# A change to a kernel

A Trainium2 kernel in raw Bass. Each change is traced through the code before it is run; then its result is given, and at the end why.

## The inputs

From the reference program:

~~~python
D_MODEL = 1024
BATCH = 1
SEQ = 2048
DEPTH = 1
CHUNK = 64
N_MEM = 256
ROPE_THETA = 10000.0
EPS = 1e-6
NEG = -1e30
SWA_HEADS = 8
SWA_KV_HEADS = 2
SWA_GROUP = SWA_HEADS // SWA_KV_HEADS
SWA_HEAD_DIM = 64
SWA_WINDOW = 128
SWA_WIN_CHUNKS = SWA_WINDOW // CHUNK
MLA_HEADS = 4
MLA_Q_RANK = 192
MLA_KV_RANK = 128
MLA_NOPE_DIM = 64
MLA_ROPE_DIM = 32
MLA_QK_DIM = MLA_NOPE_DIM + MLA_ROPE_DIM
MLA_V_DIM = 64
MLA_QBLOCK = 128
MEM_HEADS = 4
MEM_HEAD_DIM = 64
COL_SWA_Q = SWA_HEADS * SWA_HEAD_DIM
COL_SWA_K = SWA_KV_HEADS * SWA_HEAD_DIM
COL_SWA_V = SWA_KV_HEADS * SWA_HEAD_DIM
COL_MLA_Q = MLA_Q_RANK
COL_MLA_KV = MLA_KV_RANK
COL_MLA_KR = MLA_ROPE_DIM
COL_MEM_Q = MEM_HEADS * MEM_HEAD_DIM
COL_SIZES = (COL_SWA_Q, COL_SWA_K, COL_SWA_V, COL_MLA_Q, COL_MLA_KV, COL_MLA_KR, COL_MEM_Q)
D_IN = sum(COL_SIZES)
SPLIT_POINTS = tuple(int(v) for v in np.cumsum(COL_SIZES)[:-1])
D_FF = 4 * D_MODEL
kernel_name = "hybrid_swa_mla_memxattn_block"
def setup_inputs(seed: int = 0) -> dict:
    key = jax.random.key(seed)
    ks = jax.random.split(key, 24)
    f32 = jnp.float32
    def w(k, shape, fan_in):
        return jax.random.normal(k, shape, f32) * (fan_in ** -0.5)
    def gain(k, shape):
        return 1.0 + 0.02 * jax.random.normal(k, shape, f32)
    L = DEPTH
    return {
        "x": jax.random.normal(ks[0], (BATCH, SEQ, D_MODEL), f32),
        "mem": jax.random.normal(ks[1], (BATCH, N_MEM, D_MODEL), f32),
        "g_attn": gain(ks[2], (L, D_MODEL)),
        "w_in": w(ks[3], (L, D_MODEL, D_IN), D_MODEL),
        "swa_q_norm": gain(ks[4], (L, SWA_HEAD_DIM)),
        "swa_k_norm": gain(ks[5], (L, SWA_HEAD_DIM)),
        "swa_sinks": 0.5 * jax.random.normal(ks[6], (L, SWA_HEADS), f32),
        "mla_q_a_norm": gain(ks[7], (L, MLA_Q_RANK)),
        "mla_w_uq": w(ks[8], (L, MLA_Q_RANK, MLA_HEADS * MLA_QK_DIM), MLA_Q_RANK),
        "mla_kv_a_norm": gain(ks[9], (L, MLA_KV_RANK)),
        "mla_w_ukv": w(ks[10], (L, MLA_KV_RANK, MLA_HEADS * (MLA_NOPE_DIM + MLA_V_DIM)), MLA_KV_RANK),
        "mla_q_norm": gain(ks[11], (L, MLA_QK_DIM)),
        "mla_k_norm": gain(ks[12], (L, MLA_QK_DIM)),
        "mem_norm": gain(ks[13], (L, D_MODEL)),
        "mem_w_kv": w(ks[14], (L, D_MODEL, 2 * MEM_HEADS * MEM_HEAD_DIM), D_MODEL),
        "mem_q_norm": gain(ks[15], (L, MEM_HEAD_DIM)),
        "mem_k_norm": gain(ks[16], (L, MEM_HEAD_DIM)),
        "w_o": w(ks[17], (L, MIX_WIDTH, D_MODEL), MIX_WIDTH),
        "g_ffn": gain(ks[18], (L, D_MODEL)),
        "w_ff1": w(ks[19], (L, D_MODEL, D_FF), D_MODEL),
        "w_ff2": w(ks[20], (L, D_FF, D_MODEL), D_FF),
    }
def setup_inputs(seed=0):
    import zlib
    import numpy as np
    out = dict(_drawn_inputs(seed))
    spreads = {}
    factors = {'g_attn': 8.0,
     'swa_q_norm': 8.0,
     'swa_k_norm': 8.0,
     'swa_sinks': 8.0,
     'mla_q_a_norm': 8.0,
     'mla_kv_a_norm': 8.0,
     'mla_q_norm': 8.0,
     'mla_k_norm': 8.0,
     'mem_norm': 8.0,
     'mem_q_norm': 8.0,
     'mem_k_norm': 8.0,
     'g_ffn': 9.482}
    for name, (base, spread) in spreads.items():
        noise = np.random.default_rng([zlib.crc32(name.encode()), seed]).standard_normal(out[name].shape)
        drawn = base * np.exp(spread * noise) if base else spread * noise
        out[name] = __import__('jax').numpy.asarray(drawn.astype(out[name].dtype))
    for name, factor in factors.items():
        out[name] = (out[name] * factor).astype(out[name].dtype)
    return out
~~~

## The kernel

This version passes the check below. Parts that the changes do not touch are left out, as marked.

~~~python
from contextlib import ExitStack
import numpy as np
import concourse.bass as bass
from concourse import mybir
ALU = mybir.AluOpType
ACT = mybir.ActivationFunctionType
AX = mybir.AxisListType
F32 = mybir.dt.float32
F32R = mybir.dt.float32r
P = 128
SEQ, DM, FF = 2048, 1024, 4096
NMEM = 256
KD = DM // P
NT = SEQ // P
CHUNK = 64
EPS = 1e-6
THETA = 10000.0
SH, SKV, SD = 8, 2, 64
# ... lines 19 to 30 left out
HP = SH // 2
# ... lines 32 to 54 left out
def wait(eng, sem, value, alone=True):
    if not isinstance(value, int) or value > 0:
        eng.wait_ge(sem, value)
    if alone and not isinstance(value, int) and eng.engine in ALONE:
        eng.sem_inc(ALONE[eng.engine], 1)
class Chain:
    def __init__(self, eng, sem, n, per_tile):
        self.eng, self.sem, self.n, self.per, self.k = eng, sem, n, per_tile, 0
    def add(self, ins):
        ins.then_inc(self.sem, 1)
        self.k += 1
# ... lines 66 to 91 left out
UQ = 512
# ... lines 93 to 98 left out
    def sb(name, shape):
        R[name] = nc.alloc_sbuf_tensor_at(f"a_{name}", shape, F32R, offset=R["at"])
        R["at"] += 4 * int(np.prod(shape[1:]))
# ... lines 102 to 151 left out
def early_visits(nc, ctx, A, S, R, x_at):
    def at(name, shape, off, dt=F32):
        return nc.alloc_sbuf_tensor_at(f"e_{name}", shape, dt, offset=off)
    sems = []
    def sem(name):
        sems.append(nc.alloc_semaphore(f"e_{name}"))
        return sems[-1]
    KB, HC = 1024, DM // 2
    w_at, m_at = R["at"], R["at"] + 32 * KB
    w_hi, w_lo = at("w_hi", [P, KD // 2, DM], w_at, F32R), at("w_lo", [P, KD // 2, DM], w_at + 16 * KB, F32R)
    m_hi = [at(f"m_hi{b}", [P, HP, P], m_at + 2 * KB * b, F32R) for b in range(2)]
    m_lo = [at(f"m_lo{b}", [P, HP, P], m_at + 4 * KB + 2 * KB * b, F32R) for b in range(2)]
    raw = [at(f"raw{k}", [P, DM], x_at + 4 * KB * k) for k in range(HP)]
    x2 = [at(f"x2{v}", [P, DM], x_at + 4 * KB * v) for v in range(NE)]
# ... lines 166 to 176 stand in the diff
        for k in range(HP):
            sp.dma_start(raw[k][:, :], A["w_o"][0, k * P:(k + 1) * P, :]).then_inc(raw_loaded[k], 16)
    def load_swa(sp, v):
        if v >= 2:
            m_split_wait(sp, v - 2)
# ... lines 182 to 193 left out
    def split_w_lo(eng, k, done):
        eng.wait_ge(w_hi_done, k + 1)
        eng.tensor_tensor(w_lo[:, k, :], raw[k][:, :], w_hi[:, k, :].bitcast(F32), ALU.subtract).then_inc(done, 1)
    def split_m_hi(ac, v):
# ... lines 198 to 200 left out
        ac.activation(m_hi[v % 2][:, :, :], swa[v % 2][:, :, :], ACT.Copy).then_inc(m_hi_done, 1)
    def split_m_lo(eng, v, done):
        eng.wait_ge(m_hi_done, v + 1)
        eng.tensor_tensor(m_lo[v % 2][:, :, :], swa[v % 2][:, :, :], m_hi[v % 2][:, :, :].bitcast(F32), ALU.subtract).then_inc(done, 1)
    def first_highs(pe, banks):
        m_split_wait(pe, 0)
        pe.wait_ge(w_hi_done, HP)
        for a in range(2):
            cols = slice(a * HC, (a + 1) * HC)
# ... lines 210 to 217 stand in the diff
                if k == HP - 1:
                    ins.then_inc(y_made, 1)
    def half(pe, bank, v, a):
        if a == 0:
            m_split_wait(pe, v)
        pe.wait_ge(added, 2 * v + a - 1)
        cols = slice(a * HC, (a + 1) * HC)
        for k in range(HP):
            ins = products(pe, bank, [(m_hi[v % 2][:, k, :], m_lo[v % 2][:, k, :], w_hi[:, k, cols], w_lo[:, k, cols])],
                           first=k == 0, last=k == HP - 1)
        ins.then_inc(y_made, 1)
    def add(dve, bank, v, a):
        dve.wait_ge(y_made, 2 * v + a + 1)
        dve.wait_ge(x_loaded[v], 16)
        part = x2[v][:, a * HC:(a + 1) * HC]
        dve.tensor_tensor(part, bank, part, ALU.add).then_inc(added, 1)
    def all_stored(eng):
# ... lines 235 to 242 stand in the diff
    KVW = 2 * MH * MD
    def over(name, shape, offset, dt=F32):
        return nc.alloc_sbuf_tensor_at("m_" + name, shape, dt, offset=offset)
    KB = 1024
# ... lines 247 to 258 left out
    half, junk = sb("m_half", [P, 8]), at["junk"]
    pT, pM, pK = banks
# ... lines 261 to 274 left out
    def sync(sp):
# ... lines 276 to 280 left out
        for i in range(2):
            ks = slice(i * KD // 2, (i + 1) * KD // 2)
            sp.dma_start(w_raw[:, ks, :], A["mem_w_kv"][0].rearrange("(k p) n -> p k n", p=P)[:, ks, :]).then_inc(w_loaded[i], 16)
# ... lines 284 to 303 left out
    def gpsimd_means(pool):
        for b in range(NMT):
            pool.wait_ge(squared, b + 1)
            pool.tensor_scalar(stat[b][:, 0:1], stat[b][:, 0:1], 1.0 / DM, EPS, ALU.mult, ALU.add).then_inc(averaged, 1)
            pool.wait_ge(averaged, b + 1)
            pool.tensor_tensor(stat[b][:, 0:1], stat[b][:, 0:1], half[:, 0:1], ALU.pow).then_inc(rms, 1)
        for b in range(NMT):
            pool.wait_ge(k_summed, b + 1)
            pool.tensor_scalar(stat[b][:, 4:8], stat[b][:, 4:8], 1.0 / MD, EPS, ALU.mult, ALU.add).then_inc(k_averaged, 1)
            pool.wait_ge(k_averaged, b + 1)
            pool.tensor_tensor(stat[b][:, 4:8], stat[b][:, 4:8], half[:, 0:4], ALU.pow).then_inc(k_rms, 1)
    def scalar(ac):
# ... lines 316 to 319 left out
        for k in range(KD):
            ac.wait_ge(w_loaded[k // (KD // 2)], 16)
            ac.activation(w_hi[:, k, :], w_raw[:, k, :], ACT.Copy, scale=g_mem[:, k:k + 1]).then_inc(w_hi_done, 1)
    def scalar_weights(ac, x_squared):
        ac.wait_ge(x_squared, 1)
        ac.wait_ge(g_col_loaded, 16)
        for k in range(KD):
            ac.wait_ge(in_loaded[k], 16)
            ac.activation(W["in_hi"][:, k, :], in_raw[:, k, :], ACT.Copy, scale=g_col[:, k:k + 1]).then_inc(in_hi_done, 1)
# ... lines 329 to 333 left out
        for b in range(NMT):
            ac.wait_ge(made, b + 1)
            ac.wait_ge(rms, NMT)
            ac.activation(kv[:, b, :], pM[b], ACT.Copy, scale=stat[b][:, 0:1]).then_inc(kept, 1)
# ... lines 338 to 345 left out
    def vector(dve):
# ... lines 347 to 349 left out
        for k in range(KD):
            dve.wait_ge(w_hi_done, k + 1)
            dve.scalar_tensor_tensor(out=w_lo[:, k, :], in0=w_raw[:, k, :], scalar=g_mem[:, k:k + 1],
                                     in1=w_hi[:, k, :].bitcast(F32), op0=ALU.mult, op1=ALU.subtract).then_inc(w_lo_done, 1)
    def vector_weights(dve):
        for k in range(KD):
            dve.wait_ge(in_hi_done, k + 1)
            dve.scalar_tensor_tensor(out=W["in_lo"][:, k, :], in0=in_raw[:, k, :], scalar=g_col[:, k:k + 1],
                                     in1=W["in_hi"][:, k, :].bitcast(F32), op0=ALU.mult, op1=ALU.subtract).then_inc(in_lo_done, 1)
        dve.wait_ge(k_gain_loaded, 32)
        dve.tensor_tensor(k_gain[:, 0, :], k_gain[:, 0, :], k_gain[:, 1, :], ALU.mult).then_inc(gain_made, 1)
# ... lines 361 to 370 left out
        for b in range(NMT):
            dve.wait_ge(k_rms, b + 1)
            dve.tensor_tensor(kn[b][:, :, :], kv[:, b, 0:MH * MD].rearrange("p (h d) -> p h d", d=MD),
                              over_width(stat[b][:, 4:8], MD), ALU.mult).then_inc(k_scaled, 1)
        dve.wait_ge(gain_made, 1)
        for b in range(NMT):
            dve.wait_ge(k_scaled, b + 1)
            dve.tensor_tensor(kn[b][:, :, :], kn[b][:, :, :], over_heads(k_gain[:, 0, :], MH), ALU.mult).then_inc(k_normed, 1)
# ... lines 379 to 415 left out
def front(nc, ctx, ident, A, S, W, R, X, E):
    SCALE = float(SD) ** -0.5
    KEYS = 2 * CHUNK
    NB8 = 2 * HP
    B_PE, R_PE, C_PE, D_PE = 3, 3, 2, 2
    N_ACT, N_POOL, N_DVE = 6, 3, 12
    H_ACT, H_DVE = 7, 5
    L_ACT, L_POOL, L_DVE = 4, 3, 10
    W_DVE, V_POOL = 6, 4
    sems = list(E["sems"])
    with ExitStack() as c:
        def sb(name, shape, dt=F32):
            return c.enter_context(nc.sbuf_tensor("p_" + name, shape, dt))
        def ps(name, shape):
            return c.enter_context(nc.psum_tensor("p_" + name, shape, F32))
        def sem(name):
            sems.append(nc.alloc_semaphore("p_" + name))
            return sems[-1]
# ... lines 434 to 487 left out
        kr = sb("kr", [P, 2, LR])
        stat_l = sb("stat_l", [P, 2, LH])
# ... lines 490 to 495 stand in the diff
                             for j in range(2)] for e, x in enumerate(("hi", "lo")))
        pP = [ps(f"pP{j}", [P, 512]) for j in range(2)]
        pG = ps("pG", [P, 1024])
        pB = ps("pB", [P, 512])
        pC = ps("pC", [P, 512])
        pD = ps("pD", [P, 1024])
        q_turned = [pG[e * SD:(e + 1) * SD, 0:HP * P].rearrange("d (k n q) -> d k n q", k=HP, n=2) for e in range(2)]
        turned_view = [p[:, :].rearrange("p (k q) -> p k q", q=P) for p in (pG, pD)]
        key_view = [pD[0:MD, b * 512:(b + 1) * 512].rearrange("d (h q) -> d h q", q=P) for b in range(2)]
        y_bank = [p[:, :] for p in pP]
        O = opening(nc, c, sb, sem, ident, A, S, W, x, X["loaded"], at, xT_hi[1], xT_lo[1],
                    (turned_view, (pB[:, :], pC[:, :]), key_view))
# ... lines 508 to 516 left out
        projected = sem("projected")
        n_act, n_pool, n_dve = sem("n_act"), sem("n_pool"), sem("n_dve")
# ... lines 519 to 523 left out
        l_turned, m_hi_done, m_lo_done = sem("l_turned"), sem("m_hi_done"), sem("m_lo_done")
        l_hi_done, l_lo_done = sem("l_hi_done"), sem("l_lo_done")
        lv_hi_done, lv_lo_done = sem("lv_hi_done"), sem("lv_lo_done")
        scored, w_dve, exp_done, scaled = sem("scored"), sem("w_dve"), sem("exp_done"), sem("scaled")
        p_turned, p_hi_done, p_lo_done = sem("p_turned"), sem("p_hi_done"), sem("p_lo_done")
        weighed, out_made = sem("weighed"), sem("out_made")
        m_stored, lv_stored, l_stored, mo_stored = (R["front_" + n] for n in ("m_stored", "lv_stored", "l_stored", "mo_stored"))
        def steps(eng, body, drain, prepare=None, between=None):
# ... lines 532 to 549 left out
        with nc.Block() as block:
            @block.sync
            def _(sp):
# ... lines 553 to 558 left out
                def load_tab_s(t):
                    wait(sp, n_dve, (t.n - 1) * N_DVE)
# ... lines 561 to 590 left out
                def store_m(t):
                    wait(sp, m_hi_done, t.n + 1)
# ... lines 593 to 601 left out
                def drain(ta, tb, tc):
                    sp.wait_ge(projected, NT * B_PE)
# ... lines 604 to 629 left out
                def body(i, s):
                    if s == NT - 1:
                        sp.wait_ge(x_turned, NT)
                        sp.wait_ge(x_squared, NT)
                        sp.wait_ge(projected, (NT - 1) * B_PE)
# ... lines 635 to 662 left out
            def _(pool):
# ... lines 664 to 680 left out
                pool.memset(prob[:, :, KEYS:], 0.0).then_inc(const_made, 1)
# ... lines 682 to 694 left out
                def head_roots(t, st):
                    wait(pool, n_dve, t.n * N_DVE + 6)
                    st.link(pool.tensor_scalar(stat[:, :], stat[:, :], EPS, 1.0, ALU.add, ALU.mult))
                    st.link(pool.tensor_tensor(stat[:, :], stat[:, :], consts[:, 16:32], ALU.pow))
                def head_gains(t, st, after):
                    wait(pool, n_dve, t.n * N_DVE + after)
                    st.link(pool.tensor_tensor(nrm[:, :, :], nrm[:, :, :], g_qk[:, :, :], ALU.mult))
                    st.end()
                def split_values(t):
                    wait(pool, l_dve, (t.n - 1) * L_DVE)
                    pool.tensor_scalar(kr[:, t.b, :], proj[:, C_KR:C_MQ], 1.0, 1.0, ALU.mult, ALU.mult).then_inc(kr_kept, 1)
# ... lines 706 to 716 left out
                def scale_probs(t):
                    wait(pool, w_dve, (t.n + 1) * W_DVE)
                    pool.tensor_tensor(prob[:, :, 0:KEYS], prob[:, :, 0:KEYS], over_width(sums[:, :], KEYS), ALU.mult).then_inc(scaled, 1)
# ... lines 720 to 723 left out
                def latent_roots(t, st):
                    wait(pool, l_dve, t.n * L_DVE + 3)
                    flat = stat_l[:, :, :].rearrange("p a h -> p (a h)")
                    st.link(pool.tensor_scalar(flat, flat, 1.0 / LD, EPS, ALU.mult, ALU.add))
                    st.link(pool.tensor_tensor(flat, flat, consts[:, 16:16 + 2 * LH], ALU.pow))
                def latent_gains(t, st):
                    wait(pool, l_dve, t.n * L_DVE + 6)
                    st.link(pool.tensor_tensor(lh[:, :, :, :], lh[:, :, :, :],
                                               g_lat[:, :, :].rearrange("p a (b d) -> p a b d", b=1)
                                               .broadcast_to([P, 2, LH, LD]), ALU.mult))
                    st.end()
                def constant_row():
                    pool.memset(R["k_lo"][LD:LD + 1, :, :].bitcast(F32), 1.0).then_inc(R["k_filled"], 1)
                    pool.wait_ge(R["k_filled"], 1)
# ... lines 738 to 746 stand in the diff
                    l = Chain(pool, l_pool, tb.n, L_POOL)
                    latent_roots(tb, l)
                    scale_probs(tb)
                    latent_gains(tb, l)
                    E["split_m_lo"](pool, 3)
# ... lines 752 to 756 left out
                def body(i, s):
# ... lines 758 to 764 left out
                    if live(t, NT):
                        wait(pool, x_squared, t.n + 1)
                        pool.tensor_scalar(stat_x[t.b][:, 1:2], stat_x[t.b][:, 0:1], 1.0 / DM, EPS, ALU.mult, ALU.add).then_inc(x_rms, 1)
# ... lines 768 to 779 left out
            def _(ac):
                ac.preload_act_table(ACT.Exp)
                O["scalar"](ac)
                def prepare():
                    O["scalar_keys"](ac)
                    wait(ac, sink_loaded, 16)
                    for n in range(2):
                        for e in range(2):
                            half = slice(e * CHUNK, (e + 1) * CHUNK)
                            ac.activation(sink[half, n * HP:(n + 1) * HP], sink_raw[half, :].rearrange("p (k e) -> p k e", e=2)[:, :, e],
                                          ACT.Copy, scale=1.0 / SCALE).then_inc(sink_made, 1)
                    wait(ac, up_loaded, 16 * 3)
                    wait(ac, g_up_loaded, 16 * 3)
                    for k, (r, w) in enumerate(UP):
                        ac.activation(up_his[k][0:r, :], up_raw[k][0:r, :], ACT.Copy, scale=g_up[0:r, k:k + 1]).then_inc(up_hi, 1)
                def keep(st, t, j):
                    a, z = CUTS[j]
                    src, by = pP[(t.b + j) % 2][:, 0:z - a], stat_x[t.b][:, 2:3]
                    wait(ac, projected, t.n * B_PE + j + 1)
# ... lines 799 to 824 left out
                def prob_high(t):
                    wait(ac, p_turned, t.n + 1)
                    wait(ac, weighed, t.n)
                    ac.activation(p_hi[:, :, :], pD[:, :].rearrange("p (n q) -> p n q", n=2), ACT.Copy).then_inc(p_hi_done, 1)
                def scale_latents(t, turn):
                    st = Chain(ac, lat_made, t.n, 2)
                    wait(ac, n_pool, t.n * N_POOL + 2)
                    wait(ac, r_turned, (t.n - 1) * R_PE + turn)
                    st.add(ac.activation(lat[:, 0:2, :].rearrange("p a q -> p (a q)")[:, 0:LQR], proj[:, C_QA:C_KVA], ACT.Copy,
                                         scale=stat[:, 14:15]))
                    st.add(ac.activation(lat[:, 2, :], proj[:, C_KVA:C_KR], ACT.Copy, scale=stat[:, 15:16]))
                    st.end()
                def take_queries(t, st):
                    wait(ac, up_made, t.n * C_PE + 1)
                    wait(ac, l_dve, (t.n - 1) * L_DVE + 6)
                    st.add(ac.activation(lq[:, :, :], pB[:, 0:LH * LD].rearrange("p (h d) -> p h d", d=LD), ACT.Copy))
                def square_queries(t, st):
                    st.add(ac.activation(sq_lq[:, :, :], pB[:, 0:LH * LD].rearrange("p (h d) -> p h d", d=LD), ACT.Square))
                def take_keys(t, st):
                    wait(ac, up_made, t.n * C_PE + 2)
                    wait(ac, lv_lo_done, t.n)
                    st.add(ac.activation(lkv[:, :, :], pC[:, :].rearrange("p (h d) -> p h d", h=LH), ACT.Copy))
# ... lines 847 to 852 stand in the diff
                def square_keys(t, st):
                    st.add(ac.activation(sq_lk[:, :, :], pC[:, :].rearrange("p (h d) -> p h d", h=LH)[:, :, 0:LN], ACT.Square))
                    st.end()
                def take_out(t):
                    wait(ac, weighed, t.n + 1)
                    wait(ac, mo_stored[t.b], 16 * t.pair)
                    src = pD[0:SD, :].rearrange("d (n k e q) -> d k n e q", n=2, k=HP, e=2)
# ... lines 860 to 865 left out
                def mem_high(t, src):
                    wait(ac, m_turned, t.n + 1)
                    wait(ac, m_stored, 32 * t.n)
                    ac.activation(m_hi[:, :, :], src.rearrange("p (k q) -> p k q", q=P), ACT.Copy).then_inc(m_hi_done, 1)
                def drain(ta, tb, tc):
                    prob_high(ta)
                    ac.wait_ge(projected, NT * B_PE)
# ... lines 873 to 879 left out
                    take_values(tb)
                    square_keys(tb, l)
# ... lines 882 to 893 stand in the diff
                    keys_taken(tc, h)
                    query_high(tc, h, 2, 0)
# ... lines 896 to 903 left out
                    square_queries(tc, l)
                    take_keys(tc, l)
# ... lines 906 to 912 stand in the diff
                    wait(ac, l_stored[1], 32 * tb.n)
                    latent_high(tb, 1, pD, l_hi)
                    prob_high(tc)
                    for j, src in enumerate((pC, pG)):
                        latent_high(tc, j, src, last_hi)
                    take_out(tc)
                def body(i, s):
# ... lines 920 to 932 left out
                    if live(t0, NT):
                        wait(ac, n_dve, (t0.n - 1) * N_DVE + 7)
# ... lines 935 to 963 left out
                    if live(t, NT):
                        wait(ac, x_turned, t.n + 1)
                        wait(ac, projected, (t.n - 1) * B_PE)
                        ac.activation(xT_hi[t.b][:, :, :], pG[:, :].rearrange("p (k q) -> p k q", q=P), ACT.Copy).then_inc(x_hi_done, 1)
# ... lines 968 to 984 left out
                    if live(t0, NT):
                        wait(ac, kr_kept, t0.n)
                        wait(ac, n_dve, (t0.n - 1) * N_DVE + 8)
# ... lines 988 to 991 left out
            def _(dve):
                O["vector"](dve)
                def prepare():
# ... lines 995 to 997 left out
                    for k, (r, w) in enumerate(UP):
                        wait(dve, up_hi, k + 1)
                        dve.scalar_tensor_tensor(out=up_los[k][0:r, :], in0=up_raw[k][0:r, :], scalar=g_up[0:r, k:k + 1],
                                                 in1=up_his[k][0:r, :].bitcast(F32), op0=ALU.mult, op1=ALU.subtract).then_inc(up_lo, 1)
# ... lines 1002 to 1031 left out
                def norm_heads(t, n):
                    heads = proj[:, 0:C_V].rearrange("p (h d) -> p h d", d=SD)
                    wait(dve, r_turned, t.n * R_PE)
                    n.add(dve.tensor_tensor(nrm[:, :, :], heads, over_width(stat[:, 0:10], SD), ALU.mult))
                def norm_mem(t, n):
                    wait(dve, m_turned, t.n)
                    n.add(dve.tensor_tensor(mem_q[:, :, :, :].rearrange("p k d e -> p k e d"),
                                            proj[:, C_MQ:].rearrange("p (k e d) -> p k e d", e=2, d=MD),
                                            over_width(stat[:, 10:14], MD).rearrange("p (k e) d -> p k e d", e=2), ALU.mult))
                def row_max(t, w):
                    wait(dve, scored, t.n + 1)
                    src = pG[:, :].rearrange("p (b k) -> p b k", k=KEYS)
                    if first(t):
                        dve.tensor_reduce(tops[:, 0:HP], src[:, 0:HP, 0:CHUNK], AX.X, ALU.max).then_inc(first_tops, 1)
                        wait(dve, first_tops, 1)
                        w.add(dve.tensor_reduce(tops[:, HP:], src[:, HP:, :], AX.X, ALU.max))
                    else:
                        w.add(dve.tensor_reduce(tops[:, :], src, AX.X, ALU.max))
                    w.settle()
                    w.link(dve.tensor_tensor(tops[:, :], tops[:, :], sink[:, :], ALU.max))
                def below_max(t, w):
                    src = pG[:, :].rearrange("p (b k) -> p b k", k=KEYS)
# ... lines 1054 to 1059 stand in the diff
                    wait(dve, l_pool, t.n * L_POOL + 3)
                    wait(dve, tab_l_loaded[t.b], 16 * (t.pair + 1))
                    tab = tab_l[t.b]
                    hs = LR // 2
                    tail = lh[:, :, :, :].rearrange("p a h d -> p (a h) d")[:, :, LN:]
                    l.add(dve.tensor_tensor(lturn[:, :, 0:hs], tail[:, :, hs:], over_heads(tab[:, LR:LR + hs], 2 * LH), ALU.mult))
                    l.link(dve.tensor_tensor(lturn[:, :, hs:], tail[:, :, 0:hs], over_heads(tab[:, LR + hs:], 2 * LH), ALU.mult))
                    l.link(dve.tensor_tensor(tail, tail, over_heads(tab[:, 0:LR], 2 * LH), ALU.mult))
                    l.link(dve.tensor_tensor(tail, tail, lturn[:, :, :], ALU.add))
                    l.end()
                def rotate_heads(t, n):
                    wait(dve, n_pool, t.n * N_POOL + 3)
                    wait(dve, tab_s_loaded[t.b], 16 * (t.pair + 1))
                    tab = tab_s[t.b]
                    hs = SD // 2
                    n.add(dve.tensor_tensor(turned[:, :, 0:hs], nrm[:, :, hs:], over_heads(tab[:, SD:SD + hs], SH + SKV), ALU.mult))
                    n.link(dve.tensor_tensor(turned[:, :, hs:], nrm[:, :, 0:hs], over_heads(tab[:, SD + hs:], SH + SKV), ALU.mult))
                    n.link(dve.tensor_tensor(nrm[:, :, :], nrm[:, :, :], over_heads(tab[:, 0:SD], SH + SKV), ALU.mult))
                    n.link(dve.tensor_tensor(nrm[:, :, :], nrm[:, :, :], turned[:, :, :], ALU.add))
                    n.end()
                def prob_sums(t, w):
                    wait(dve, exp_done, t.n + 1)
                    if first(t):
                        dve.memset(prob[:, 0:HP, CHUNK:KEYS], 0.0).then_inc(const_made, 1)
# ... lines 1084 to 1097 left out
                def mem_low(t, src):
                    wait(dve, m_hi_done, t.n + 1)
                    dve.tensor_tensor(m_lo[:, :, :], src.rearrange("p (k q) -> p k q", q=P), m_hi[:, :, :].bitcast(F32),
                                      ALU.subtract).then_inc(m_lo_done, 1)
                def norm_latents(t, l):
# ... lines 1103 to 1105 left out
                    l.add(dve.tensor_tensor(lh[:, 0, :, :], lq[:, :, :], over_width(stat_l[:, 0, :], LD), ALU.mult))
                    l.add(dve.tensor_tensor(lh[:, 1, :, 0:LN], lkv[:, :, 0:LN], over_width(stat_l[:, 1, :], LN), ALU.mult))
                    l.add(dve.tensor_tensor(lh[:, 1, :, LN:], over_heads(kr[:, t.b, :], LH),
                                            over_width(stat_l[:, 1, :], LR), ALU.mult))
                def drain(ta, tb, tc):
                    n = Chain(dve, n_dve, tc.n, N_DVE)
                    head_sums(tc, n)
                    rotate_latents(ta)
# ... lines 1114 to 1129 stand in the diff
                    h = Chain(dve, h_dve, tc.n, H_DVE)
                    key_lows(tc, h, 3)
                    lat_low(tc, h, pG[:, 512:], 1)
# ... lines 1133 to 1137 left out
                    E["add"](dve, y_bank[1], 0, 1)
                    latent_low(ta, 1, pD, l_hi, l_lo)
                    E["add"](dve, y_bank[0], 1, 0)
                    norm_latents(tb, l)
# ... lines 1142 to 1151 stand in the diff
                    E["add"](dve, y_bank[0], 2, 0)
                    latent_low(tb, 0, pC, l_hi, l_lo)
                    E["add"](dve, y_bank[1], 2, 1)
# ... lines 1155 to 1158 left out
                    E["add"](dve, y_bank[0], 3, 0)
                    latent_low(tc, 0, pC, last_hi, last_lo)
                    E["add"](dve, y_bank[1], 3, 1)
                    latent_low(tc, 1, pG, last_hi, last_lo)
                def body(i, s):
# ... lines 1164 to 1166 left out
                    n = Chain(dve, n_dve, tn.n, N_DVE)
# ... lines 1168 to 1217 left out
            def _(pe):
                def cut(t, j, inside=None):
# ... lines 1220 to 1231 left out
                    ins.then_inc(projected, 1)
# ... lines 1233 to 1241 left out
                def score(t, before=None):
# ... lines 1243 to 1263 left out
                    for j in range(NB8 if before is None else ALONE_FIRST, 9):
# ... lines 1265 to 1276 left out
                        ins.then_inc(weighed, 1)
                def weigh(t):
# ... lines 1279 to 1286 stand in the diff
                    ins.then_inc(m_turned, 1)
                def turn_latents(t, e, out):
                    for c in range(LC):
# ... lines 1290 to 1296 left out
                def turn_heads(t):
                    wait(pe, n_dve, (t.n + 1) * N_DVE)
                    for k in range(HP):
                        ins = pe.transpose(pG[:, k * P:(k + 1) * P], nrm[:, 2 * k:2 * k + 2, :].rearrange("p h d -> p (h d)"), ident[:, :])
                    ins.then_inc(r_turned, 1)
                def turn_keys(t):
                    for h in range(SKV):
                        ins = pe.transpose(pB[0:SD, h * P:(h + 1) * P], nrm[:, SH + h, :], ident[:, :])
                    ins.then_inc(r_turned, 1)
                def turn_probs(t):
                    wait(pe, scaled, t.n + 1)
                    for b in range(NB8):
                        ins = pe.transpose(pD[:, b * P:(b + 1) * P], prob[:, b, 0:KEYS], ident[:, :])
                    ins.then_inc(p_turned, 1)
# ... lines 1311 to 1329 stand in the diff
                    score(tc)
                    wait(pe, l_lo_done, ta.n * 2 + 2)
                    turn_probs(tb)
                    E["half"](pe, y_bank[1], 1, 1)
                    E["half"](pe, y_bank[0], 2, 0)
# ... lines 1335 to 1338 left out
                    E["half"](pe, y_bank[1], 2, 1)
                    wait(pe, out_made, (tb.n + 1) * 2)
                    turn_latents(tb, 1, pD)
                    E["half"](pe, y_bank[0], 3, 0)
# ... lines 1343 to 1349 stand in the diff
                    weigh(tc)
                def body(i, s):
                    t0 = tile_at(i, s)
# ... lines 1353 to 1361 left out
                    if live(t, NT):
                        wait(pe, x_loaded[t.b], 16 * (t.pair + 1))
                        wait(pe, w_dve, (t.n - 3) * W_DVE + 4)
                        for k in range(KD):
                            ins = pe.transpose(pG[:, k * P:(k + 1) * P], x[t.b][:, k * P:(k + 1) * P], ident[:, :])
# ... lines 1367 to 1378 left out
                    if s == NT - 1:
                        wait(pe, w_dve, (t.n - 1) * W_DVE + 4)
# ... lines 1381 to 1420 left out
KH = KD // 2
# ... lines 1422 to 1435 left out
def mlp(nc, ctx, F, A, S, out, bank):
# ... lines 1437 to 1440 left out
    def at(name, shape, off, dt=F32):
        return nc.alloc_sbuf_tensor_at(f"f_{name}", shape, dt, offset=base + off)
    def sem(name):
        return ctx.enter_context(nc.semaphore(f"f_{name}"))
    KB = 1024
# ... lines 1446 to 1511 left out
    Q1, Q2, Q6, Q7, Q4, Q5, Q3 = range(NOPS)
# ... lines 1513 to 1582 left out
        def store(u, ks=range(NOPS)):
# ... lines 1584 to 1782 left out
    def vector(dve):
# ... lines 1784 to 1786 left out
        def square(a, u, read, done):
            wait(dve, read, u.n + 1)
            x = a[u.par][:, :]
            dve.scalar_tensor_tensor(out=x, in0=x, scalar=0.0, in1=x, op0=ALU.max, op1=ALU.mult).then_inc(done, 1)
# ... lines 1791 to 1938 left out
    T.update(sync=sync, gpsimd=gpsimd, scalar=scalar, vector=vector, tensor=tensor)
    return T
def attend_and_project(nc, ctx, ident, F, A, S, R, E, banks, M):
# ... lines 1942 to 1982 left out
    at = {}
# ... lines 1984 to 2067 left out
        first, half, last = (portion_slot[v * 2 * KH + i] for i in (0, KH - 1, 2 * KH - 1))
# ... lines 2069 to 2118 left out
    for half in range(2):
# ... lines 2120 to 2136 left out
    KB = 1024
    room = dict(at=R["at"] - F["base"])
    def sb(name, shape, dt=F32, at=None):
        if at is None:
            at = room["at"]
            room["at"] += -(-int(np.prod(shape[1:])) // 8) * 32
        return nc.alloc_sbuf_tensor_at(f"a_{name}", shape, dt, offset=F["base"] + at)
    def sem(name):
        return ctx.enter_context(nc.semaphore(f"a_{name}"))
    kp_hi, k_hi, k_lo, vals, q_hi, q_lo = (R[x] for x in ("kp_hi", "k_hi", "k_lo", "vals", "q_hi", "q_lo"))
    first_rows, last_rows = 124 * KB, 156 * KB
    prob = [sb(f"prob{b}", [P, UQ], at=first_rows + 2 * KB * b) for b in range(R32)]
# ... lines 2149 to 2172 left out
    half_ = sb("half", [P, 1], at=206 * KB + 64)
# ... lines 2174 to 2181 left out
    qk_done, exp_done, pv_done = sem("qk_done"), sem("exp_done"), sem("pv_done")
# ... lines 2183 to 2190 left out
    m_hi_done, m_lo_done = sem("m_hi_done"), sem("m_lo_done")
    y_made, added, squared, rms, normed = sem("y_made"), sem("added"), sem("squared"), sem("rms"), sem("normed")
# ... lines 2193 to 2205 left out
    def y_bank(v, a):
# ... lines 2207 to 2226 left out
        for half in range(2):
# ... lines 2228 to 2236 left out
    def sync(sp):
        rest = min(min(at[x]) for x in ("kp_load", "q_load", "ql_load", "k_load", "v_load"))
        for s in slots:
# ... lines 2240 to 2280 left out
            for v in of("x_load", s):
                t, part = visits[v]
                wait(sp, x2_stored[v % RX], 16 * (v // RX))
                wait(sp, normed, sum(x[1] for x in visits[:max(v - RX + 1, 0)]))
# ... lines 2285 to 2325 left out
    def gpsimd(pool):
# ... lines 2327 to 2341 left out
        pool.tensor_scalar(pick_r[:, :, :], pick[:, :, :], 1.0, 1.0, ALU.mult, ALU.mult).then_inc(picks_made, 1)
        for s in slots:
            for v, ks in of("m_split", s - 1):
                if v < ON_POOL:
                    pool.wait_ge(m_hi_done, v + 1)
                    pool.tensor_tensor(m_lo[m_of(v)][:, :, :], swa[visits[v][0] % 2][:, :, :], m_hi[m_of(v)][:, :, :].bitcast(F32),
                                       ALU.subtract).then_inc(m_lo_done, 1)
            if 0 <= s < N:
                c0 = steps[s][2]
                pool.wait_ge(exp_done, s + 1)
# ... lines 2352 to 2355 left out
            for t in of("square", s):
                pool.wait_ge(squared, t + 1)
                wait(pool, rms, 2 * t)
                pool.tensor_scalar(stat[:, 1:2], stat[:, 0:1], 1.0 / DM, EPS, ALU.mult, ALU.add).then_inc(rms, 1)
                pool.wait_ge(rms, 2 * t + 1)
                wait(pool, normed, t)
# ... lines 2362 to 2376 left out
            for n, half in of("w_sum", s):
                if n == 0 and half == 0:
                    pool.wait_ge(normed, NT - 2)
# ... lines 2380 to 2385 left out
    def scalar(ac):
        ac.preload_act_table(ACT.Exp)
        for s in slots:
            if 0 <= s < N:
# ... lines 2390 to 2392 left out
                scale = float(units[U]["hd"]["D"]) ** -0.5
# ... lines 2394 to 2397 left out
                if d0 >= 0:
# ... lines 2399 to 2402 left out
                    ac.activation(dst[CHUNK:, d0 + CHUNK:], src[CHUNK:, d0 + CHUNK:], ACT.Exp, scale=scale).then_inc(exp_done, 1)
                else:
                    ac.activation(dst[:, :], src[:, :], ACT.Exp, scale=scale).then_inc(exp_done, 1)
                if on_act[s]:
                    wait(ac, pv_done, s + 1 - RP)
                    ac.activation(p_hi[s % RP][:, :], src[:, :], ACT.Exp, scale=scale).then_inc(hi_act, 1)
            for U in of("turn", s):
                ac.wait_ge(row_turned, U + 1)
                ac.wait_ge(q_loaded[U % RQ], 16 * (U // RQ + 1))
                D = units[U]["hd"]["D"]
# ... lines 2413 to 2432 left out
            for v, ks in of("m_split", s):
                t, part = visits[v]
                wait(ac, y_made, 2 * (v - 1) if v not in EARLY[1:] else 2 * EARLY[0])
                if part:
                    ac.wait_ge(scaled, 4 * (t // QT + 1) - (2 if ks == early(v) else 0))
                    if v == EARLY[-1]:
                        ac.wait_ge(m_lo_done, LOCAL[-1] + 1)
                    ac.activation(some(m_hi[m_of(v)], ks), some(mixed[t // QT % 2], ks)[:, :, t % QT * P:(t % QT + 1) * P], ACT.Copy).then_inc(m_hi_done, 1)
                else:
# ... lines 2442 to 2444 left out
                    ac.activation(m_hi[v % 2][:, :, :], swa[t % 2][:, :, :], ACT.Copy).then_inc(m_hi_done, 1)
            for t in of("square", s):
# ... lines 2447 to 2451 left out
                wait(ac, normed, t)
                ac.activation(xn[:, :], x2[v % RX][:, :], ACT.Square, accum_out=stat[:, 0:1]).then_inc(squared, 1)
            for t in of("norm", s):
                ac.wait_ge(squared, t + 1)
                ac.wait_ge(rms, 2 * t + 2)
                ac.activation(xn[:, :], x2[visit_of[t, 1] % RX][:, :], ACT.Copy, scale=stat[:, 2:3]).then_inc(normed, 1)
# ... lines 2458 to 2467 left out
    def take_h(dve, t, e):
# ... lines 2469 to 2474 left out
        dve.tensor_tensor(hT[t % 2][:, e * KH:(e + 1) * KH, :], turned_bank(t, e),
                          over_width(g_col[:, e * KH:(e + 1) * KH], P), ALU.mult).then_inc(kept, 1)
# ... lines 2477 to 2479 left out
    def vector(dve):
# ... lines 2481 to 2502 left out
        def cast(r):
            c0 = steps[r][2]
            dve.wait_ge(exp_done, r + 1)
            wait(dve, pv_done, r + 1 - RP)
            dve.tensor_copy(p_hi[r % RP][:, c0:], prob[r % R32][:, c0:]).then_inc(hi_dve, 1)
        def scale(g, i):
            part = mixed[g // 2 % 2][:, (2 if i == 0 else 0) + g % 2, :]
            dve.wait_ge(spread, 2 * g + i + 1)
            dve.tensor_tensor(part, part, spread_bank(g, i), ALU.mult).then_inc(scaled, 1)
# ... lines 2512 to 2514 left out
        def split_m(v, ks):
            t, part = visits[v]
            raw = some(mixed[t // QT % 2], ks)[:, :, t % QT * P:(t % QT + 1) * P] if part else swa[t % 2][:, :, :]
            dve.wait_ge(m_hi_done, split_count(v, ks[0]))
            if v == ON_POOL:
                dve.wait_ge(m_lo_done, ON_POOL)
            dve.tensor_tensor(some(m_lo[m_of(v)], ks), raw, some(m_hi[m_of(v)], ks).bitcast(F32), ALU.subtract).then_inc(m_lo_done, 1)
        def add(v, a):
            dve.wait_ge(y_made, 2 * v + a + 1)
            dve.wait_ge(x_loaded[v % RX], 16 * (v // RX + 1))
            half = x2[v % RX][:, a * HC:(a + 1) * HC]
            dve.tensor_tensor(half, y_bank(v, a)[:, :], half, ALU.add).then_inc(added, 1)
        for s in slots:
# ... lines 2528 to 2571 left out
            for j, part in of("t_low", s):
                ks = slice(part * KH // 2, (part + 1) * KH // 2)
# ... lines 2574 to 2579 left out
    def tensor(pe):
# ... lines 2581 to 2589 left out
        for s in slots:
            for n in of("chunk", s)[0::2]:
                chunk_scores(n)
            if 0 <= s < N:
# ... lines 2594 to 2600 left out
                wait(pe, exp_done, s + 1 - RS)
# ... lines 2602 to 2628 left out
            for v, a, k in of("portion", s):
# ... lines 2630 to 2632 left out
                if k == 0:
                    if (v, a) == (NV - QT, 0):
                        pe.wait_ge(max_done, len(chunks))
                        pe.wait_ge(exp_done, N)
# ... lines 2637 to 2654 left out
            for t, e in of("turn_h", s):
                pe.wait_ge(normed, t + 1)
# ... lines 2657 to 2675 left out
    def rows_left(eng):
        eng.wait_ge(normed, NT)
# ... lines 2678 to 2689 left out
def hybrid_block(nc, x, mem, g_attn, w_in, swa_q_norm, swa_k_norm, swa_sinks, mla_q_a_norm, mla_w_uq,
# ... lines 2691 to 2699 left out
    S = dict(
        mix=dram("mix", [P, HP, SEQ]),
        q_mem=dram("q_mem", [2, MD, 2, MP, SEQ]), k_mem=dram("k_mem", [2, MD, MH, NMEM]), k_mem_low=dram("k_mem_low", [MD + 1, MH, NMEM]),
        v_mem=dram("v_mem", [P, MH, NMEM // P, 2, VW]),
        q_mla=dram("q_mla", [2, LC, P, SEQ]), k_mla=dram("k_mla", [2, LC, P, SEQ]),
        v=dram("v", [P, LH, NT, 2, VW]),
        x2=dram("x2", [SEQ, DM]), x_local=dram("x_local", [SEQ, DM]), hop=dram("hop", [2, NOPS, P, KH, ROWS_BLK]),
        aop=dram("aop", [NOPS, HF // P, P, 2 * ROWS_BLK]))
    with ExitStack() as ctx:
# ... lines 2709 to 2720 left out
        with ExitStack() as c:
# ... lines 2722 to 2732 left out
            banks = [c.enter_context(nc.psum_tensor(f"bank{b}", [P, 512], F32)) for b in range(8)]
# ... lines 2734 to 2774 left out
~~~

## The check

Each version is built for the chip and then run in the instruction-level simulator with its race detector on. The run must end, and the outputs must be finite and agree with the reference within bounds. A version can fail by a data race, a semaphore race, a deadlock, NaN or inf, wrong values, a read of memory that it has not written, or a refusal by the build. The simulator fills memory that was never written with NaN and refuses most reads of bytes that still belong to an earlier tile.

## Change 1, to the kernel above

~~~diff
--- before.py
+++ after.py
@@ -166,11 +166,11 @@
     swa = [at(f"swa{b}", [P, HP, P], o) for b, o in enumerate((x_at + 16 * KB, (nc.sbuf_usable_end - 2 * KB) // 32 * 32))]
     raw_loaded, swa_loaded = [sem(f"raw_loaded{k}") for k in range(HP)], [sem(f"swa_loaded{b}") for b in range(2)]
     w_hi_done, w_lo_done = sem("w_hi_done"), sem("w_lo_done")
-    m_hi_done, m_lo_dve, m_lo_pool = sem("m_hi_done"), sem("m_lo_dve"), sem("m_lo_pool")
+    m_hi_done, m_lo_even, m_lo_odd = sem("m_hi_done"), sem("m_lo_even"), sem("m_lo_odd")
     y_made, added = sem("y_made"), sem("added")
     x_loaded, stored = [sem(f"x_loaded{v}") for v in range(NE)], ctx.enter_context(nc.semaphore("e_stored"))
     def m_split_wait(eng, v):
-        eng.wait_ge(m_lo_pool if v % 2 else m_lo_dve, v // 2 + 1)
+        eng.wait_ge(m_lo_odd if v % 2 else m_lo_even, v // 2 + 1)
     def w_split_wait(eng, k):
         eng.wait_ge(w_lo_done, k + 1)
     def load_raw(sp):
@@ -210,8 +210,8 @@
             for k in range(HP):
                 pe.matmul(banks[a], m_hi[0][:, k, :], w_hi[:, k, cols], start=k == 0, stop=False)
                 pe.matmul(banks[a], m_lo[0][:, k, :], w_hi[:, k, cols], start=False, stop=False)
-    def first_lows(pe, banks):
-        for k in range(HP):
+    def first_lows(pe, banks, ks):
+        for k in ks:
             w_split_wait(pe, k)
             for a in range(2):
                 ins = pe.matmul(banks[a], m_hi[0][:, k, :], w_lo[:, k, a * HC:(a + 1) * HC], start=False, stop=k == HP - 1)
@@ -235,8 +235,8 @@
         eng.wait_ge(stored, 16 * NE)
     return dict(w_hi=w_hi, w_lo=w_lo, load_raw=load_raw, load_swa=load_swa, load_x=load_x, store=store, split_w_hi=split_w_hi,
                 split_w_lo=lambda eng, k: split_w_lo(eng, k, w_lo_done), split_m_hi=split_m_hi,
-                split_m_lo=lambda eng, v: split_m_lo(eng, v, m_lo_pool if v % 2 else m_lo_dve), half=half, add=add,
-                first_highs=first_highs, first_lows=first_lows,
+                split_m_lo=lambda eng, v: split_m_lo(eng, v, m_lo_odd if v % 2 else m_lo_even), half=half, add=add,
+                first_highs=first_highs, first_lows=first_lows, m_split_wait=m_split_wait,
                 all_stored=all_stored, store_last=store_last, sems=sems, end=m_at)
 def opening(nc, c, sb, sem, ident, A, S, W, x, x_loaded, at, xT_hi1, xT_lo1, banks):
     NMT = NMEM // P
@@ -490,6 +490,7 @@
         sink_raw = sb("sink_raw", [P, SH])
         sink = sb("sink", [P, NB8])
         tops = sb("tops", [P, NB8])
+        below = sb("below", [P, NB8])
         sums = sb("sums", [P, NB8])
         prob = sb("prob", [P, NB8, KEYS + 2])
         last_hi, last_lo = ([nc.alloc_sbuf_tensor_at(f"p_last_{x}{j}", [P, LC, P], F32R, offset=at["proj"] + (2 * j + e) * 2048)
@@ -738,9 +739,11 @@
                 def drain(ta, tb, tc):
                     n = Chain(pool, n_pool, tc.n, N_POOL)
                     head_roots(tc, n)
+                    pool.wait_ge(projected, NT * B_PE)
+                    E["split_m_lo"](pool, 0)
+                    E["m_split_wait"](pool, 0)
+                    constant_row()
                     head_gains(tc, n, 8)
-                    pool.wait_ge(projected, NT * B_PE)
-                    constant_row()
                     E["split_m_lo"](pool, 1)
                     split_values(tc)
                     value_lows(tb)
@@ -847,6 +850,12 @@
                 def exponent(t):
                     wait(ac, w_dve, t.n * W_DVE + 4)
                     ac.activation(prob[:, :, 0:KEYS + 1], prob[:, :, 0:KEYS + 1], ACT.Exp, scale=SCALE).then_inc(exp_done, 1)
+                def exponents(t):
+                    wait(ac, w_dve, t.n * W_DVE + 4)
+                    wait(ac, p_turned, t.n)
+                    for b in range(NB8):
+                        ac.activation(prob[:, b, 0:KEYS], pG[:, b * KEYS:(b + 1) * KEYS], ACT.Exp, bias=below[:, b:b + 1], scale=SCALE)
+                    ac.activation(prob[:, :, KEYS], prob[:, :, KEYS], ACT.Exp, scale=SCALE).then_inc(exp_done, 1)
                 def take_values(t):
                     wait(ac, lv_stored, 16 * t.n)
                     ac.activation(lv[:, :, 0, 0:LV], pC[:, :].rearrange("p (h d) -> p h d", h=LH)[:, :, LN:], ACT.Copy).then_inc(lv_hi_done, 1)
@@ -882,12 +891,12 @@
                     for k in range(2, HP):
                         E["split_w_hi"](ac, k)
                     mem_high(tc, pB[:, 256:512])
+                    exponents(tb)
+                    scale_latents(tc, 2)
                     E["split_m_hi"](ac, 1)
-                    scale_latents(tc, 2)
                     take_out(ta)
                     h = Chain(ac, h_act, tc.n, H_ACT)
                     lat_high(tc, h, pG[:, 512:], 1)
-                    exponent(tb)
                     wait(ac, l_stored[0], 32 * ta.n)
                     latent_high(ta, 0, pC, l_hi)
                     E["split_m_hi"](ac, 2)
@@ -906,7 +915,7 @@
                     take_values(tc)
                     square_keys(tc, l)
                     E["split_m_hi"](ac, 3)
-                    exponent(tc)
+                    exponents(tc)
                     wait(ac, l_stored[0], 32 * tb.n)
                     latent_high(tb, 0, pC, l_hi)
                     take_out(tb)
@@ -1054,6 +1063,10 @@
                     wait(dve, p_turned, t.n)
                     w.add(dve.tensor_tensor(prob[:, :, 0:KEYS], src, over_width(tops[:, :], KEYS), ALU.subtract))
                     w.add(dve.tensor_tensor(prob[:, :, KEYS], sink[:, :], tops[:, :], ALU.subtract))
+                def below_tops(t, w):
+                    w.add(dve.tensor_scalar(below[:, :], tops[:, :], -SCALE, 1.0, ALU.mult, ALU.mult))
+                    wait(dve, p_turned, t.n)
+                    w.add(dve.tensor_tensor(prob[:, :, KEYS], sink[:, :], tops[:, :], ALU.subtract))
                 def rotate_latents(t):
                     l = Chain(dve, l_dve, t.n, L_DVE)
                     l.k = 6
@@ -1114,16 +1127,16 @@
                     prob_low(ta)
                     w = Chain(dve, w_dve, tb.n, W_DVE)
                     row_max(tb, w)
-                    E["split_m_lo"](dve, 0)
+                    below_tops(tb, w)
                     wait(dve, n_pool, tc.n * N_POOL + 2)
                     norm_mem(tc, n)
                     norm_heads(tc, n)
                     E["split_w_lo"](dve, 0)
                     mem_low(tc, pB[:, 256:512])
-                    below_max(tb, w)
-                    for k in range(1, HP):
+                    E["split_w_lo"](dve, 1)
+                    rotate_heads(tc, n)
+                    for k in range(2, HP):
                         E["split_w_lo"](dve, k)
-                    rotate_heads(tc, n)
                     E["add"](dve, y_bank[0], 0, 0)
                     l = Chain(dve, l_dve, tb.n, L_DVE)
                     latent_sums(tb, l)
@@ -1142,10 +1155,10 @@
                     E["split_m_lo"](dve, 2)
                     w = Chain(dve, w_dve, tc.n, W_DVE)
                     row_max(tc, w)
+                    below_tops(tc, w)
                     prob_low(tb)
                     rotate_latents(tb)
                     E["add"](dve, y_bank[1], 1, 1)
-                    below_max(tc, w)
                     l = Chain(dve, l_dve, tc.n, L_DVE)
                     latent_sums(tc, l)
                     prob_sums(tc, w)
@@ -1279,8 +1292,8 @@
                     weights_made(t)
                     for m in range(12):
                         weigh_part(t, m)
-                def turn_mem(t, out):
-                    wait(pe, n_dve, t.n * N_DVE + 8)
+                def turn_mem(t, out, normed=8):
+                    wait(pe, n_dve, t.n * N_DVE + normed)
                     wait(pe, l_act, (t.n - 1) * L_ACT + 2)
                     for k in range(MP):
                         ins = pe.transpose(out[:, k * P:(k + 1) * P], mem_q[:, k, :, :].rearrange("p d e -> p (d e)"), ident[:, :])
@@ -1311,19 +1324,20 @@
                 def drain(ta, tb, tc):
                     score(tb)
                     weigh(ta)
-                    turn_mem(tc, pB[:, 256:512])
+                    turn_mem(tc, pB[:, 256:512], 7)
                     wait(pe, l_dve, (ta.n + 1) * L_DVE)
                     wait(pe, l_act, (tb.n + 1) * L_ACT)
                     turn_latents(ta, 0, pC)
                     pe.wait_ge(n_act, NT * N_ACT)
                     E["first_highs"](pe, y_bank)
-                    wait(pe, w_dve, tb.n * W_DVE + 4)
+                    wait(pe, exp_done, tb.n + 1)
                     turn_lat(tc, pG[:, 512:])
-                    E["first_lows"](pe, y_bank)
+                    E["first_lows"](pe, y_bank, range(2))
                     turn_heads(tc)
                     turn_keys(tc)
                     wait(pe, out_made, (ta.n + 1) * 2)
                     turn_latents(ta, 1, pD)
+                    E["first_lows"](pe, y_bank, range(2, HP))
                     E["half"](pe, y_bank[0], 1, 0)
                     wait(pe, l_lo_done, ta.n * 2 + 1)
                     wait(pe, m_lo_done, tc.n + 1)
@@ -1343,7 +1357,7 @@
                     wait(pe, l_lo_done, tb.n * 2 + 2)
                     turn_probs(tc)
                     E["half"](pe, y_bank[1], 3, 1)
-                    wait(pe, w_dve, tc.n * W_DVE + 4)
+                    wait(pe, exp_done, tc.n + 1)
                     wait(pe, l_dve, (tc.n + 1) * L_DVE)
                     turn_latents(tc, 0, pC)
                     turn_latents(tc, 1, pG)
~~~

### Trace

1. Hunks in order.
 - `m_lo_dve`/`m_lo_pool` become `m_lo_even`/`m_lo_odd`; `m_split_wait` follows.
 - `first_lows` takes `ks`. The returned dict uses the new names and exports `m_split_wait`.
 - New SBUF tensor `below`, `[P, NB8]` F32, 32 bytes per partition.
 - GpSimd drain: the `projected` wait, `split_m_lo` 0, a self wait and `constant_row` come before `head_gains`.
 - ScalarE: new `exponents` reads `pG` directly, with bias `below`. It replaces `exponent(tb)` (moved earlier, before `scale_latents`) and `exponent(tc)`.
 - VectorE: new `below_tops`. In the drain it replaces `below_max` for tb and tc, earlier each time; `split_m_lo` 0 goes away; `rotate_heads` goes between `split_w_lo` 1 and 2.
 - TensorE: `turn_mem` waits for `n_dve` + 7 in the drain; `exp_done` waits replace two `w_dve` + 4 waits; `first_lows` is split into 0..1 and 2..3.

2. Names. Is an old semaphore name still read? `m_split_wait`, `split_m_lo` and both `sem(...)` calls use the new ones, and `E["m_split_wait"]` is in the returned dict. `exponent` and `below_max` stay defined for the body. `first_lows` has two call sites, each with `ks`. Closed.

3. `m_lo_even` has two producers: GpSimd for v=0 and VectorE for v=2. Can a wait for 1 be met by the v=2 increment? VectorE's `split_m_lo` 2 waits `m_hi_done` 3. `load_swa(sp, 2)` runs `m_split_wait(sp, 0)`, which is `m_lo_even >= 1`, before refilling `swa[0]`, and `split_m_hi` 2 reads that buffer. ScalarE's wait for the load lies in left-out lines, unchanged by the diff. So v=0's increment precedes v=2's. Values: 1 after v=0, 2 after v=2; `m_lo_odd` goes 1, 2, both from GpSimd. Closed by the load's wait.

4. Data of `m_lo[0]`. GpSimd writes it after `pool.wait_ge(projected, NT * B_PE)` and `m_hi_done >= 1`; the same guards already stood before v=1 on GpSimd. Its operands are SBUF, so the ban on PSUM for GpSimd does not apply. TensorE reads it only after `m_split_wait(pe, 0)`. VectorE's rewrite for v=2 follows `m_hi(2)`, which overwrites `m_hi[0]` and so must come after the first products. `constant_row` follows both the `projected` wait and the self wait on v=0. Closed.

5. Can GpSimd's new order deadlock? `head_roots` goes first and needs `n_dve` + 6 from `head_sums(tc)`, the first VectorE chain of the drain. It supplies `n_pool` + 2, on which `norm_mem`, `norm_heads` and `scale_latents` wait. Then `split_m_lo` 0 needs `split_m_hi` 0. That call must stand before line 882 on ScalarE, since 1, 2 and 3 follow in the printed lines and the counts go in order. The printed ScalarE work ahead of it waits on no `n_pool` + 3. `head_gains` comes next and needs `n_dve` + 8. VectorE reaches that after `row_max(tb)`, `below_tops(tb)` and `norm_heads`, none of which needs `m_lo` 0. `rotate_heads` then gets `n_pool` + 3. No cycle.

6. `n_dve` counts. 6 from `head_sums` (`head_roots` waits for 6), `norm_mem` makes 7, `norm_heads` 8, `rotate_heads` 9 to 12 = `N_DVE`. In the drain `norm_mem(tc, n)` does come before `norm_heads(tc, n)`, so 7 means `mem_q` is written. VectorE's queue is strict FIFO per the Trainium skill's PSUM page. `pB` is not touched by `norm_heads`, so leaving the eighth count out frees no bank reader. Closed.

7. `w_dve` counts. `row_max` 1 and 2, `below_tops` 3 and 4, `prob_sums` up to 6. `exponents` waits for `t.n * W_DVE + 4`, so both `below` and `prob[:, :, KEYS]` are written. `tops` into `below` is a same-engine read after write, now directly adjacent. Does anything settle it? `Chain.link` lies in left-out lines. `row_max` calls `w.settle()` and then `w.link(...)`; `rotate_heads` uses `add`, `link`, `link`, `link`, where the waits needed fall after the second and third. Both fit a `link` that waits after its own instruction; a wait beforehand would make the explicit `settle` redundant. Then `tops` has landed when `row_max` returns. This is inferred, so some risk stays. The `sink` to `prob` subtraction reads the same settled `tops`.

8. `exponents` as instructions. Input `pG[:, b * 128:(b + 1) * 128]`, b = 0..7, covers 1024 columns, 4 per bank, no slice crossing a bank. Bias `below[:, b:b + 1]` is a `[P, 1]` SBUF operand, output F32 in SBUF: legal. Value: exp(SCALE·s − SCALE·top) with SCALE = 1/8, an exact scaling; the greatest exponent is 0, so no overflow. The last ACTIVATE handles column 128. Column 129 is the zero padding, untouched.

9. Who else touches `pG` while ScalarE reads it? After `score(tb)`, TensorE does `weigh` (`pD`), `turn_mem` (`pB`), `turn_latents(ta, 0, pC)`, `first_highs` (`pP`). It then waits `exp_done >= tb.n + 1` before `turn_lat(tc, pG[:, 512:])`. `exp_done` is on the ninth ACTIVATE, and ScalarE is FIFO, so the eight reads are over. `turn_heads` into `pG` follows later. VectorE's `row_max` read is over by `w_dve`. For tc, `turn_latents(tc, 1, pG)` likewise waits `exp_done >= tc.n + 1`. Lines 1335 to 1338 are left out; the old code had to leave `pG` alone there until `w_dve` + 4, whose replacement stands at the same later place. Closed.

10. `prob` and `below` overwrites. `exponents` waits `p_turned >= t.n`: the previous tile's `turn_probs` has read `prob`. `below_tops` waits likewise before column 128. `below` for tc is written after `scored` of tc; `score(tc)` follows TensorE's `exp_done` wait for tb, so ScalarE has finished with tb's `below`. Closed.

11. Deadlock at tc: `below_tops(tc)` waits for `turn_probs(tb)`. That needs `scaled` from GpSimd, after `prob_sums(tb)`, and `l_lo_done >= ta.n * 2 + 2` from `latent_low(ta, 1)`, printed earlier on VectorE. `scale_probs(tb)` stands before `latent_gains(tb)`. TensorE issues `turn_probs(tb)` right after `score(tc)`, ahead of the second half of visit 1. `prob_low(tb)` needed the same turn anyway. No cycle.

12. Deadlock at tb: ScalarE's `exponents(tb)` needs only VectorE's early `below_tops`; `scale_latents(tc, 2)` follows, then `take_out(ta)`, then `lat_high`. TensorE waits for `exp_done`, then turns the latents, then `first_lows` 0..1, needing `w_lo_done` 2. VectorE makes that before `rotate_heads`, on which `turn_heads` waits. `first_lows` 2..3 comes after `turn_latents(ta, 1, pD)`, whose `out_made` comes from `take_out(ta)`; it needs `w_lo_done` 4, which VectorE gives before its first `add`. Closed.

13. Split accumulation. The `pP` groups stay open while TensorE writes `pG`, `pB` and `pD`. Zero regions are per bank, so those starts do not clear `pP`'s bits. `stop` and the `y_made` increments still belong to k = 3 only. `turn_keys` writes `pB`'s bank: `mem_low` still precedes `rotate_heads`, whose completion `turn_heads` awaits, so its read is over. Closed.

14. Weighing. Space grows by 32 bytes; the total cannot be formed from the printed lines. No fault was found. The riskiest new access is ScalarE's read of `pG`, closed by `wait(pe, exp_done, tb.n + 1)` and its tc twin. Residual risk lies in the hidden `link` and the left-out drain lines. Forecast: the version passes.

Verdict before the run: it passes the check (chance of passing: 81 in 100).

### Result

The version passed the check. It also gave the right result on a Trainium2 chip.

## Why change 1 passed

A near version failed with a data race:

~~~text
RaceCondition: Serialization hazard (Pool instruction with Q7 core 6 writing SBUF partitions 96-111 then Pool instruction with Q7 core 0 writing SBUF partitions 96-111): the earlier instruction is Pool instruction #256 and engine Pool is only synchronized with Pool instructions through #255 when the current instruction issues; two Q7 cores both reading, or both writing, the same 16 SBUF partitions at the same time can corrupt data and hang the Pool engine (seen on trn2 hardware). Make the Pool engine wait for the earlier instruction's completion before it issues the current one.
Earlier instruction:
[cut]
~~~

From that version to this one:

~~~diff
--- before.py
+++ after.py
@@ -237,5 +237,5 @@
                 split_w_lo=lambda eng, k: split_w_lo(eng, k, w_lo_done), split_m_hi=split_m_hi,
                 split_m_lo=lambda eng, v: split_m_lo(eng, v, m_lo_odd if v % 2 else m_lo_even), half=half, add=add,
-                first_highs=first_highs, first_lows=first_lows,
+                first_highs=first_highs, first_lows=first_lows, m_split_wait=m_split_wait,
                 all_stored=all_stored, store_last=store_last, sems=sems, end=m_at)
 def opening(nc, c, sb, sem, ident, A, S, W, x, x_loaded, at, xT_hi1, xT_lo1, banks):
@@ -742,4 +742,5 @@
                     pool.wait_ge(projected, NT * B_PE)
                     E["split_m_lo"](pool, 0)
+                    E["m_split_wait"](pool, 0)
                     constant_row()
                     head_gains(tc, n, 8)
~~~

The easiest place to break is GpSimd's new order in `drain`: `E["split_m_lo"](pool, 0)` directly before `constant_row()`.

The subtraction writes `m_lo[0]`, shaped `[P, HP, P]` and starting at partition 0, so core 6 writes partitions 96-111. The memset in `constant_row` writes `R["k_lo"][LD:LD + 1, :, :]`. Its cores are counted from its own start partition. With LD likely 96 (`MLA_QK_DIM` is 64 + 32; the definition of LD is not printed), that row belongs to core 0. Two different cores then write the same 16 partitions, although the bytes differ.

The Trainium skill's GPSIMD page says consecutive Pool instructions are no barrier between cores. The map from the start partition is a settled fact, and the message supplies the 16-partition rule.

`E["m_split_wait"](pool, 0)` makes Pool wait for `m_lo_even >= 1`, the subtraction's completion. The near version lacks that line and its export. Its message names core 6 then core 0 on 96-111, with Pool synchronized only through #255 while #256 is outstanding. #256 is likely the subtraction; the pair is cut.

After the memset, `pool.wait_ge(R["k_filled"], 1)` guards `head_gains`. Before the change, `constant_row` followed `head_gains`, whose chain, in left-out code, likely settled it.

The trace in hindsight. The pass was forecast, but the deciding place was only brushed. Step 4 records that `constant_row` follows "the self wait on v=0", yet closes on the data of `m_lo[0]` and never asks which Q7 cores write partitions 96-111. Step 14 ranks the read of `pG` as riskiest instead. That read is indeed ordered by the `exp_done` waits.

Recounts hold: `n_dve` 6, 7, 8, then 9 to 12; `w_dve` 4 before `exponents`; eight slices, four per bank; `m_lo_even` 1 then 2.

Step 7 guessed at `link`; steps 3, 5 and 9 leaned on left-out lines. The clean run settles these doubts for the checker, and the right output on the chip agrees for that run.

To carry over. When a move puts a GpSimd instruction starting at a nonzero partition behind one starting at partition 0, count each one's Q7 cores from its own start partition.
